# A change to a kernel

A Trainium2 kernel in raw Bass. Each change is traced through the code before it is run; then its result is given, and at the end why.

## The inputs

From the reference program:

~~~python
D_MODEL = 1024
BATCH = 1
SEQ = 256
DEPTH = 1
DEC_BATCH = 8
DEC_SEQ = 1
PAST_LEN = 2048
PAGE_SIZE = 128
N_META = 16
D_POOL = D_MODEL // 2
N_POOL_GROUPS = 4
POOL_GROUP = D_POOL // N_POOL_GROUPS
POOL_WINDOWS = (2, 4, 8, 16)
POOL_BUF = max(POOL_WINDOWS) - 1
D_CONV = D_MODEL // 2
CONV_WIDTH = 3
CONV_BUF = CONV_WIDTH - 1
D_IN_PROJ = D_POOL + 3 * D_CONV + 2 * D_MODEL
N_EXPERTS = 32
TOP_K = 4
D_FF = D_MODEL
SWIGLU_LIMIT = 7.0
SWIGLU_ALPHA = 1.702
MOE_BLOCK = 128
RMS_EPS = 1e-5
kernel_name = 'hybrid_pool_shortconv_moe_step'
_drawn_inputs = setup_inputs
def setup_inputs(seed: int = 0) -> dict:
    key = jax.random.key(seed)
    ks = jax.random.split(key, 24)
    n = jax.random.normal
    f32 = jnp.float32
    return {
        'x_prompt': n(ks[0], (BATCH, SEQ, D_MODEL), f32),
        'x_sample': n(ks[1], (DEC_BATCH, DEC_SEQ, D_MODEL), f32),
        'state_pool': n(ks[2], (DEPTH, DEC_BATCH, POOL_BUF, D_POOL), f32),
        'state_conv': n(ks[3], (DEPTH, DEC_BATCH, CONV_BUF, D_CONV), f32),
        'meta_tokens': n(ks[4], (N_META, D_MODEL), f32),
        'g_mix': 1.0 + 0.01 * n(ks[5], (DEPTH, D_MODEL), f32),
        'w_in': n(ks[6], (DEPTH, D_MODEL, D_IN_PROJ), f32) * D_MODEL ** -0.5,
        'w_pool_grp': n(ks[7], (DEPTH, N_POOL_GROUPS, POOL_GROUP, POOL_GROUP), f32) * POOL_GROUP ** -0.5,
        'pool_scale': 1.0 + 0.02 * n(ks[8], (DEPTH, D_POOL), f32),
        'w_pool_up': n(ks[9], (DEPTH, D_POOL, D_MODEL), f32) * D_POOL ** -0.5,
        'w_conv': n(ks[10], (DEPTH, CONV_WIDTH, D_CONV), f32) * CONV_WIDTH ** -0.5,
        'w_conv_out': n(ks[11], (DEPTH, D_CONV, D_MODEL), f32) * D_CONV ** -0.5,
        'w_o': n(ks[12], (DEPTH, D_MODEL, D_MODEL), f32) * D_MODEL ** -0.5,
        'g_ffn': 1.0 + 0.01 * n(ks[13], (DEPTH, D_MODEL), f32),
        'w_router': n(ks[14], (DEPTH, D_MODEL, N_EXPERTS), f32) * D_MODEL ** -0.5,
        'b_router': 0.01 * n(ks[15], (DEPTH, N_EXPERTS), f32),
        'w_gu': n(ks[16], (DEPTH, N_EXPERTS, D_MODEL, 2 * D_FF), f32) * D_MODEL ** -0.5,
        'b_gu': 0.01 * n(ks[17], (DEPTH, N_EXPERTS, 2 * D_FF), f32),
        'w_down': n(ks[18], (DEPTH, N_EXPERTS, D_FF, D_MODEL), f32) * D_FF ** -0.5,
        'b_down': 0.01 * n(ks[19], (DEPTH, N_EXPERTS, D_MODEL), f32),
        'g_final': 1.0 + 0.01 * n(ks[20], (D_MODEL,), f32),
    }
def setup_inputs(seed=0):
    import zlib
    import numpy as np
    out = dict(_drawn_inputs(seed))
    spreads = {}
    factors = {'b_gu': 8.0, 'b_down': 8.0, 'g_final': 5.868}
    for name, (base, spread) in spreads.items():
        noise = np.random.default_rng([zlib.crc32(name.encode()), seed]).standard_normal(out[name].shape)
        drawn = base * np.exp(spread * noise) if base else spread * noise
        out[name] = __import__('jax').numpy.asarray(drawn.astype(out[name].dtype))
    for name, factor in factors.items():
        out[name] = (out[name] * factor).astype(out[name].dtype)
    return out
~~~

## The kernel

This version passes the check below. Parts that the changes do not touch are left out, as marked.

~~~python
from contextlib import ExitStack
import concourse.bass as bass
from concourse import mybir
ALU = mybir.AluOpType
ACT = mybir.ActivationFunctionType
AXX = mybir.AxisListType.X
F32 = mybir.dt.float32
F32R = mybir.dt.float32r
BF16 = mybir.dt.bfloat16
I32 = mybir.dt.int32
U32 = mybir.dt.uint32
P = 128
D = 1024
KT = D // P
HALF = 512
CH = HALF // P
META, PROMPT, SAMPLE = 16, 256, 8
TOK = PROMPT + SAMPLE
COLS = META + TOK
NT = 3
WINDOWS = (2, 4, 8, 16)
PBUF, CBUF, CW = 15, 2, 3
E, TOPK = 32, 4
SLOTS = 64
ROUNDS = -(-TOK // SLOTS)
ITEMS = ROUNDS * E
LIMIT, ALPHA, EPS = 7.0, 1.702, 1e-5
PARTS_AT = (0, 32, 64)
ORDER = (2, 0, 1)
BD_AT = (32, 64, 96)
AHEAD = 6
WIN_SLOTS = 6
LAST_BANKS = (6, 0, 2)
# ... lines 34 to 44 stand in the diff
          w_pool_up, w_conv, w_conv_out, w_o, g_ffn, w_router, b_router, w_gu, b_gu, w_down, b_down, g_final,
          y_prompt, y_sample, new_pool_prompt, new_conv_prompt, new_pool_sample, new_conv_sample):
    with ExitStack() as ctx:
        def sb(name, shape, dt=F32):
            return ctx.enter_context(nc.sbuf_tensor(name, shape, dt))
        def sem(name):
            return ctx.enter_context(nc.semaphore(name))
        with nc.sbuf_tensor("win_low", [P, WIN_SLOTS, 2 * D], F32R) as win_low, \
                nc.sbuf_tensor("win_high", [P, 2, 2 * D], F32R) as win_high, \
                nc.sbuf_tensor("h_high", [P, KT, COLS], F32R) as h_high, \
                nc.sbuf_tensor("values", [P, 10880 - KT * COLS], F32), \
                nc.sbuf_tensor("cb_high", [P, CH, TOK], F32R) as cb_high, \
                nc.sbuf_tensor("pa_low", [P, CH, TOK], F32R) as pa_low, \
                nc.sbuf_tensor("cb_low", [P, CH, TOK], F32R) as cb_low, \
                nc.sbuf_tensor("between", [P, 14336 - 10880 - 3 * CH * TOK], F32), \
                nc.sbuf_tensor("pa_high", [P, CH, TOK], F32R) as pa_high, \
                nc.sbuf_tensor("end_of_ring", [P, 8 * 2 * D - 14336 - CH * TOK], F32), \
                nc.sbuf_tensor("h_low", [P, KT, COLS], F32R) as h_low, \
                nc.sbuf_tensor("rest_of_half", [P, CH * D - KT * COLS], F32), \
                nc.sbuf_tensor("pool_low", [P, CH, D], F32R) as pool_low:
            pass
        with nc.sbuf_tensor("first_slots", [P, 4, 2 * D], F32), \
                nc.sbuf_tensor("wo_high_1", [P, KT, HALF], F32R) as wo_high_1, \
                nc.sbuf_tensor("wo_low_1", [P, KT, HALF], F32R) as wo_low_1, \
                nc.sbuf_tensor("second_slots", [P, 7, 2 * D], F32), \
                nc.sbuf_tensor("m_low", [P, KT, PROMPT], F32R) as m_low, \
                nc.sbuf_tensor("wo_low_0", [P, KT, HALF], F32R) as wo_low_0, \
                nc.sbuf_tensor("wo_high_0", [P, KT, HALF], F32R) as wo_high_0:
# ... lines 73 to 76 left out
        with nc.sbuf_tensor("m_high", [P, 7, HALF], F32R) as m_high:
            pass
        XP = sb("XP", [P, 7, D], BF16)
# ... lines 80 to 97 left out
        with nc.sbuf_tensor("rest_high", [P, HALF], F32) as rest_high, \
                nc.sbuf_tensor("rest_low", [P, HALF], F32) as rest_low:
            pass
        y_high = sb("y_high", [P, HALF], F32R)
        y_low = sb("y_low", [P, HALF], F32R)
# ... lines 103 to 107 left out
        PS = ctx.enter_context(nc.psum_tensor("PS", [P, 8, HALF], F32))
        hgu = work[:, 0:1024]
        sig = work[:, 1024:1536]
        act_last = work[:, HALF:2 * HALF].rearrange("p (j h s) -> p j h s", j=CH, h=2)
# ... lines 112 to 141 left out
        samp_second = sb("samp_second", [SAMPLE, D], BF16)
# ... lines 143 to 148 left out
        rests = {(2, 0): rest_high[:], (2, 1): rest_low[:],
# ... lines 150 to 159 left out
        below_small = sb("below_small", [P, P], BF16)
# ... lines 161 to 180 left out
        pool_high = by_rows(win_low[:, 4:6, :])
        conv_out = by_rows(gu_ring[:, 0:2, :])
        conv_low = by_rows(win_low[:, 0:2, :])
        conv_high = by_rows(win_low[:, 2:4, :])
        win_landed = [sem(f"win_landed{s}") for s in range(WIN_SLOTS)]
        x_landed = [sem(f"x_landed{t}") for t in range(NT)]
        gmix_landed = sem("gmix_landed")
        rows_landed = sem("rows_landed")
        grp_landed = sem("grp_landed")
        up_landed = sem("up_landed")
        convout_landed = sem("convout_landed")
        wo_landed = [sem(f"wo_landed{h}") for h in range(2)]
        late_landed = sem("late_landed")
        consts = sem("consts")
        rows_turned = sem("rows_turned")
        rows_kept = sem("rows_kept")
        squared = sem("squared")
        rooted = sem("rooted")
        meaned = sem("meaned")
        normed = sem("normed")
        first_part = sem("first_part")
# ... lines 202 to 207 stand in the diff
        win_rounded = sem("win_rounded")
        win_ready = sem("win_ready")
        z_done = sem("z_done")
        z_kept = sem("z_kept")
        cv_done = sem("cv_done")
        dve = sem("dve")
        cb_ready = sem("cb_ready")
        pm_ready = sem("pm_ready")
        tails_turned = sem("tails_turned")
        tails_kept = sem("tails_kept")
        grp_done = sem("grp_done")
        pa_ready = sem("pa_ready")
        branches = sem("branches")
        up_rounded = sem("up_rounded")
        up_split = sem("up_split")
        pa_rounded = sem("pa_rounded")
        pa_split = sem("pa_split")
        cb_rounded = sem("cb_rounded")
        cb_split = sem("cb_split")
        convout_rounded = sem("convout_rounded")
        convout_split = sem("convout_split")
# ... lines 229 to 239 left out
        resid = sem("resid")
        x2_turned = sem("x2_turned")
        x2_kept = sem("x2_kept")
# ... lines 243 to 245 left out
        pick_early = sem("pick_early")
# ... lines 247 to 250 left out
        mask_ready = sem("mask_ready")
        ranks = sem("ranks")
# ... lines 253 to 303 left out
        def _(sp):
# ... lines 305 to 327 left out
            def load_wo(h):
                sp.dma_start(wo_half[h], w_o[0].rearrange("(k p) n -> p k n", p=P)[:, :, HALF * h:HALF * h + HALF]
# ... lines 330 to 339 left out
            def load_down(e, h, dynamic):
                rows = slice(HALF * h, HALF * h + HALF)
# ... lines 342 to 410 left out
            for q in range(CH):
                h, j = q // 2, 2 * (q % 2)
                sp.dma_start(down_last[:, 2 * q:2 * q + 2, :],
                             w_down[0, E - 1, HALF * h:HALF * h + HALF, :].rearrange("(p j) n -> p j n", j=CH
# ... lines 415 to 419 left out
                sp.wait_ge(fin, t + 1)
                sp.dma_start(y_prompt[0, t * P:(t + 1) * P, :], Y[:, t, :]).then_inc(stored, 16)
            sp.wait_ge(fin, 3)
            sp.dma_start(y_sample[:, 0, :], Y[0:SAMPLE, 2, :]).then_inc(stored, 16)
            sp.wait_ge(stored, 16 * 9)
        @block.gpsimd
        def _(pool):
            nc.gpsimd.memset(ident[:], 0.0).then_inc(consts, 1)
            nc.gpsimd.memset(below[:], 1.0).then_inc(consts, 1)
            nc.gpsimd.memset(table[:], -1.0).then_inc(consts, 1)
            nc.gpsimd.iota(scr_a.bitcast(I32)[:, 0:2 * SLOTS], pattern=[[0, 2], [1, SLOTS]], base=0,
                           channel_multiplier=0).then_inc(consts, 1)
            pool.wait_ge(consts, 4)
            nc.gpsimd.memset(table[:, :, NT:2 * NT], 0.0).then_inc(consts, 1)
            nc.gpsimd.affine_select(out=ident[:], in_=ident[:], compare_op=ALU.not_equal, fill=1.0, base=0,
                                    pattern=[[-1, P]], channel_multiplier=1).then_inc(consts, 1)
            nc.gpsimd.affine_select(out=below[:], in_=below[:], compare_op=ALU.is_gt, fill=0.0, base=0,
                                    pattern=[[1, P]], channel_multiplier=-1).then_inc(consts, 1)
            nc.gpsimd.tensor_copy(slot_no[:], scr_a.bitcast(I32)[:, 0:2 * SLOTS]).then_inc(consts, 1)
            for k in range(KT):
                pool.wait_ge(m_rounded, k + 1)
# ... lines 441 to 446 stand in the diff
            act.dma_start(Y[0:SAMPLE, 2, :], x_sample[:, 0, :]).then_inc(x_landed[2], 16)
            act.dma_start(Y[SAMPLE:SAMPLE + META, 2, :], meta_tokens).then_inc(x_landed[2], 16)
            nc.scalar.preload_act_table(ACT.Sqrt)
            def sum_squares(t, rows, squares):
                nc.scalar.activation(squares, Y[rows, t, :], ACT.Square,
                                     accum_out=stat[rows, 0, t:t + 1]).then_inc(squared, 1)
            act.wait_ge(dve, 3)
            for t in range(NT):
                rows = slice(0, P if t < 2 else SAMPLE + META)
                act.wait_ge(x_landed[t], 16 if t < 2 else 32)
                sum_squares(t, rows, XN1[rows, t, :])
                act.wait_ge(squared, t + 1)
                nc.scalar.activation(stat[rows, 2, t:t + 1], stat[rows, 0, t:t + 1], ACT.Sqrt, scale=1.0 / D,
                                     bias=eps[rows, :]).then_inc(rooted, 1)
            def by_chunk(block, half):
                return block.rearrange("p (k n) -> p k n", k=KT)[:, :, P * half:P * half + P]
            def round_half(half):
                act.wait_ge(win_landed[0], 16)
                nc.scalar.activation(by_chunk(win_high[:, 0, :], half), by_chunk(gu_ring[:, 0, :], half),
                                     ACT.Copy).then_inc(win_rounded, 1)
            def round_block(b):
# ... lines 468 to 480 left out
            def keep_z(n):
                if n < 12:
                    dst, cols = ((uT, COLS), (cT, COLS), (bT, TOK))[n // 4]
                    act.wait_ge(z_done, n + 1)
                    nc.scalar.activation(dst[:, n % 4, :], PS[:, n % 4, 0:cols], ACT.Copy).then_inc(z_kept, 1)
# ... lines 486 to 558 left out
            def root(n, t, squares):
                rows = slice(0, P if t < 2 else SAMPLE)
# ... lines 561 to 563 left out
            def half_squares(n, t, h):
                rows = slice(0, P if t < 2 else SAMPLE)
                if h:
                    act.wait_ge(meaned, 1 + ORDER.index(t))
                nc.scalar.activation(junk[rows, 0:HALF], Y[rows, t, HALF * h:HALF * h + HALF], ACT.Square,
                                     accum_out=stat[rows, 0, t:t + 1]).then_inc(squared, 1)
                if h:
                    act.wait_ge(squared, NT + n + 1)
                    nc.scalar.activation(stat[rows, 2, t:t + 1], stat[rows, 0, t:t + 1], ACT.Sqrt, scale=1.0 / D,
                                         bias=stat[rows, 1, t:t + 1]).then_inc(rooted, 1)
            def part(n, t, h):
                rows = slice(0, P if t < 2 else SAMPLE)
                cols = slice(HALF * h, HALF * h + HALF)
                dst = XP[:, t, cols] if t < 2 else XP[0:SAMPLE, 6, cols]
                nc.scalar.activation(dst, Y[rows, t, cols], ACT.Copy, scale=stat[rows, 3, t:t + 1]
                                     ).then_inc(first_part, 1)
            def next_part(n, t, h):
                rows = slice(0, P if t < 2 else SAMPLE)
                cols = slice(HALF * h, HALF * h + HALF)
                dst = XP[:, 2 + t, cols] if t < 2 else XP[PARTS_AT[1]:PARTS_AT[1] + SAMPLE, 6, cols]
                nc.scalar.activation(dst, rests[(t, h)][rows, :], ACT.Copy).then_inc(second_part, 1)
            def keep_turned(n, t, h):
                act.wait_ge(x2_turned, n + 1)
                if t < 2:
                    nc.scalar.activation(x2T[:, CH * h:CH * h + CH, P * t:P * t + P],
                                         PS[:, TURN_BANKS[t][h], :].rearrange("p (k t) -> p k t", k=CH),
                                         ACT.Copy).then_inc(x2_kept, 1)
                else:
                    nc.scalar.activation(x2T[:, :, 2 * P:TOK],
                                         PS[:, 4, 0:KT * SAMPLE].rearrange("p (k t) -> p k t", k=KT),
                                         ACT.Copy).then_inc(x2_kept, 1)
            act.wait_ge(resid, 1)
            for h in range(2):
                half_squares(h, 2, h)
            keep_turned(0, 2, None)
            act.wait_ge(resid, 2)
            half_squares(2, 0, 0)
            act.wait_ge(resid, 3)
            half_squares(3, 1, 0)
# ... lines 603 to 619 stand in the diff
            act.wait_ge(resid, 5)
            half_squares(5, 1, 1)
            act.wait_ge(normed, 6)
            for h in range(2):
                part(4 + h, 1, h)
            for h in range(2):
                act.wait_ge(first_rest, 5 + h)
                next_part(4 + h, 1, h)
            act.wait_ge(shifted, 1)
            nc.scalar.activation(ex, ex, ACT.Exp).then_inc(exped, 1)
            def back(i, way=spread, gate=slot_gate, bank=4):
                act.wait_ge(spread_turned, i + 1)
                nc.scalar.activation(way[:].rearrange("p t s -> p (t s)"), PS[:, bank, 0:NT * P],
                                     ACT.Copy).then_inc(spread_ready, 1)
                nc.scalar.activation(gate[:], PS[:, bank, NT * P:NT * P + 1], ACT.Copy).then_inc(spread_ready, 1)
            def high(i, gate=slot_gate, bank=4):
                act.wait_ge(down_used, 4 * i + 4)
                act.wait_ge(spread_ready, 2 * i + 2)
                nc.scalar.activation(y_high[:], PS[:, bank, :], ACT.Copy, scale=gate[:]).then_inc(high_ready, 1)
            def sigmoid(i):
                act.wait_ge(g_ready, i + 1)
                nc.scalar.activation(sig, hgu[:, 0:HALF], ACT.Sigmoid, scale=ALPHA).then_inc(sig_ready, 1)
            def keep_gate(i, first, before=0):
# ... lines 643 to 647 left out
                nc.scalar.activation(hgu[:, 0:HALF], PS[:, 0, :], ACT.Copy).then_inc(gate_kept, 1)
# ... lines 649 to 656 left out
            for t in range(NT):
                cols = P if t < 2 else SAMPLE
                nc.scalar.activation(GT[t][:, 0:cols], PS[0:E, 4, P * t:P * t + cols], ACT.Copy).then_inc(gt_kept, 1)
# ... lines 660 to 676 left out
        def _(pe):
# ... lines 678 to 683 left out
            for t in range(NT):
                pe.wait_ge(normed, 1 + t)
# ... lines 686 to 693 left out
            def turn_small_rows():
# ... lines 695 to 701 left out
                for c in range(16):
                    cols = bgu_rows[:, HALF * (c // CH):HALF * (c // CH) + HALF].rearrange("e (p j) -> e j p", j=CH)
                    last = nc.tensor.transpose(PS[:, 5, E * c:E * c + E], cols[:, c % CH, :], ident[0:E, 0:E])
# ... lines 705 to 713 left out
            for n in range(NCHUNK):
# ... lines 715 to 720 left out
                w_high, w_low = (part.rearrange("p (k n) -> p k n", k=KT)
                                 for part in (win_high[:, b % 2, :], win_low[:, b % WIN_SLOTS, :]))
                parts = ((w_high, h_high), (w_high, h_low), (w_low, h_high))
                def product(k, part, first, final):
                    w, h = parts[part]
                    return mm(PS[:, n % 4, 0:COLS - lo], w[:, k, P * (n % 2):P * (n % 2) + P], h[:, k, lo:COLS],
                              start=first, stop=final)
                if n < 2:
                    for part in range(3):
                        pe.wait_ge(*((win_rounded, n + 1), (h_ready, 6), (win_ready, n + 1))[part])
                        if part == 0:
                            pe.wait_ge(h_rounded, 6)
                        for k in range(KT):
                            last = product(k, part, k == 0 and part == 0, k == KT - 1 and part == 2)
                else:
                    pe.wait_ge(win_ready, b + 2)
                    for k in range(KT):
                        for part in range(3):
                            last = product(k, part, k == 0 and part == 0, k == KT - 1 and part == 2)
# ... lines 740 to 758 left out
            def branch(n, m, weights, values):
                parts = tuple(zip(weights, values))
                for k in range(CH):
                    for part, (w, x) in enumerate(parts):
                        last = mm(PS[:, 4 + n % 4, 0:TOK], w[:, k, P * m:P * m + P], x[:, k, :],
                                  start=(k == 0 and part == 0), stop=(k == CH - 1 and part == 2))
# ... lines 765 to 819 left out
            def count(at, lhsT, t, start, stop):
                return mm(PS[:, RANK_BANKS[at] if at < NT else COUNT_BANK, E * at:E * at + E], lhsT, mask_small[:, t, :], start=start, stop=stop)
            def fill(n):
                for _ in range(n):
                    mm(PS[:, 3, :], ones[:], XP[:, 0, 0:HALF], start=True, stop=True)
# ... lines 825 to 833 left out
                              stop=(k == KT - 1))
            last.then_inc(wo_done, 1)
            out_highs(1, 0)
            out_highs(0, 1)
            pe.wait_ge(resid, 1)
            turn_samples()
            out_lows(0, 0)
            out_lows(1, 0)
            pe.wait_ge(wr_ready, 1)
            pe.wait_ge(x2_kept, 1)
            route_rows(2)
            out_lows(0, 1)
            out_highs(1, 1, range(0, 2))
            pe.wait_ge(resid, 2)
            turn_rows(0, 0)
            out_highs(1, 1, range(2, 4))
            pe.wait_ge(resid, 3)
            turn_rows(1, 0)
            out_highs(1, 1, range(4, 6))
            pe.wait_ge(resid, 4)
            turn_rows(0, 1)
# ... lines 855 to 875 stand in the diff
                m, q = divmod(k, 2)
                for n, (part, t) in enumerate(parts):
                    last = mm(PS[:, 5, SLOTS * k:SLOTS * k + SLOTS],
# ... lines 879 to 889 stand in the diff
                last = count(3, ones[:], t, n == 0, n == NT - 1)
            last.then_inc(counted, 1)
            pe.wait_ge(pick_ready, 1)
            for k in range(KT):
                last = mm(PS[:, 5, SLOTS * k:SLOTS * k + SLOTS], by_row(P, 1, k), pick_first[:], start=False,
                          stop=(k == KT - 1))
            last.then_inc(gathered, 1)
            fill(2)
            def turn_gates():
                pe.wait_ge(mask_ready, 4)
                for t in range(NT):
                    rows = P if t < 2 else SAMPLE
                    last = nc.tensor.transpose(PS[0:E, 4, P * t:P * t + rows], G[0:rows, t, :], ident[0:rows, 0:rows])
                last.then_inc(gt_turned, 1)
            def gather():
                for k in range(KT):
                    last = gather_parts(k, ((0, 0), (2, 0), (4, 0), (1, 1), (3, 1), (5, 1), (6, 2)), True, True)
                last.then_inc(gathered, 1)
            def scatter(t, way=spread, bank=6, bias=False):
                halves = [(h, slice(SLOTS * h, SLOTS * h + SLOTS)) for h in range(2)]
                if bias:
                    for h, _ in halves:
                        mm(PS[:, bank + h, :], GT[t], bdown_rows[t][:, HALF * h:HALF * h + HALF],
# ... lines 913 to 923 left out
            def gate_up(i, u, landed, two_before, bias=None):
                pe.wait_ge(xg_ready, i + 1)
                for k in range(KT):
# ... lines 927 to 929 left out
                    for b in range(2):
                        for h in range(2):
                            last = mm(PS[SLOTS * h:SLOTS * h + SLOTS, b, :], XgT[:, k, :],
                                      w[:, D * b + HALF * h:D * b + HALF * h + HALF],
# ... lines 934 to 945 left out
            def down(i, weights=down_ring, landed=None, bank=4, before=None, acts=actT[:]):
                pe.wait_ge(spread_ready, 2 * i + 2)
                pe.wait_ge(act_ready, i + 1)
                for f in range(KT):
# ... lines 950 to 953 left out
                    for h in range(2):
                        last = mm(PS[SLOTS * h:SLOTS * h + SLOTS, bank, :], acts[:, f % 4, f // 4, :],
                                  weights[:, f, HALF * h:HALF * h + HALF], start=(f == 0), stop=(f == KT - 1))
# ... lines 957 to 960 left out
                            pe.wait_ge(low_ready, before + 1)
                        scatter(f // 2, spread, LAST_BANKS[f // 2])
            def turn(i):
                pe.wait_ge(gate_kept, i + 1)
                by_j = hgu.rearrange("s (b p j) -> s b j p", b=2, j=CH)
                for j in range(CH):
                    last = nc.tensor.transpose(PS[:, 2, P * j:P * j + P], by_j[:, 0, j, :], ident[:])
                last.then_inc(gate_turned, 1)
                pe.wait_ge(up_kept, i + 1)
                for j in range(CH):
                    last = nc.tensor.transpose(PS[:, 3, P * j:P * j + P], by_j[:, 1, j, :], ident[:])
                last.then_inc(up_turned, 1)
            def item(i, u, landed, before=None, two_before=None, bias=None):
                gate_up(i, u, landed, two_before, bias)
                if before is not None:
                    way_back(before)
                pe.wait_ge(pick_ready, i + 2)
                gather()
                if before is not None:
                    down(before)
                turn(i)
# ... lines 982 to 988 stand in the diff
            pe.wait_ge(more_ready, 1)
            more = pe.value_load(more_sb[0:1, 0:1], min_val=0, max_val=ROUNDS - 1)
            with pe.Fori(0, more * (E // 2) + (E // 2 - 3)) as pair:
                item(2 * pair + 2, 0, 16 * pair + 48, 2 * pair + 1, 2 * pair)
                item(2 * pair + 3, 1, 16 * pair + 48, 2 * pair + 2, 2 * pair + 1)
            def from_end(n):
                return more * E + (E - n)
            last, before, two_before = from_end(1), from_end(2), from_end(3)
            landed = more * (8 * E) + (8 * E + 16)
            pe.wait_ge(gt_kept, NT + 1)
            pe.wait_ge(late_landed, 80)
            item(from_end(4), 0, more * (8 * E) + 8 * E, from_end(5), from_end(6), bias=0)
            item(two_before, 1, more * (8 * E) + 8 * E, from_end(4), from_end(5), bias=1)
            item(before, 0, landed, two_before, from_end(4), bias=2)
            gate_up(last, 1, landed, two_before)
            way_back(before)
            turn(last)
            down(before)
            way_back(last, 5)
            pe.wait_ge(added, more * (3 * E) + (3 * (E - 3) + 4))
# ... lines 1009 to 1014 left out
        def _(v):
            tt, ts, stt = nc.vector.tensor_tensor, nc.vector.tensor_scalar, nc.vector.scalar_tensor_tensor
            count = [0]
            def step(ins):
                count[0] += 1
                ins.then_inc(dve, 1)
                v.wait_ge(dve, count[0])
            def mark(ins):
                count[0] += 1
                ins.then_inc(dve, 1)
            def done():
                v.wait_ge(dve, count[0])
# ... lines 1027 to 1029 left out
            mark(nc.vector.memset(XP[:, 6, :], 0.0))
# ... lines 1031 to 1041 left out
            def rstd(n, tiles):
                ts(stat[:, 1, tiles], stat[:, 0, tiles], 1.0 / D, EPS, ALU.mult, ALU.add).then_inc(meaned, 1)
                v.wait_ge(rooted, n + 1)
                step(nc.vector.reciprocal(stat[:, 3, tiles], stat[:, 2, tiles]))
            done()
            for t in range(NT):
                rows = slice(0, P if t < 2 else SAMPLE + META)
                v.wait_ge(rooted, t + 1)
                step(nc.vector.reciprocal(stat[rows, 3, t:t + 1], stat[rows, 2, t:t + 1]))
                if t == 0:
                    v.wait_ge(gmix_landed, 16)
                stt(XN1[rows, t, :], Y[rows, t, :], stat[rows, 3, t:t + 1], g_mix_all[rows, :], ALU.mult,
                    ALU.mult).then_inc(normed, 1)
            def by_chunk(block, half):
                return block.rearrange("p (k n) -> p k n", k=KT)[:, :, P * half:P * half + P]
            def low_half(half):
                v.wait_ge(win_rounded, half + 1)
                tt(by_chunk(win_low[:, 0, :], half), by_chunk(gu_ring[:, 0, :], half),
                   by_chunk(win_high[:, 0, :], half).bitcast(F32), ALU.subtract).then_inc(win_ready, 1)
            def low_block(b):
                v.wait_ge(win_rounded, b + 2)
                tt(win_low[:, b % WIN_SLOTS, :], gu_ring[:, b % WIN_SLOTS, :],
                   win_high[:, b % 2, :].bitcast(F32), ALU.subtract).then_inc(win_ready, 1)
            for n, (turned, high, rest) in enumerate(zip(turned_pieces(), h_pieces(h_high), h_pieces(h_low))):
                v.wait_ge(h_rounded, n + 1 if n < 4 else 6)
                tt(rest, turned, high.bitcast(F32), ALU.subtract).then_inc(h_ready, 1)
# ... lines 1068 to 1070 left out
            def up_rest(half):
                v.wait_ge(up_rounded, half + 1)
                rows = slice(2 * half, 2 * half + 2)
                tt(pool_low[:, rows, :], pool_up[:, rows, :], pool_high[:, rows, :].bitcast(F32), ALU.subtract
                   ).then_inc(up_split, 1)
            def convout_rest(half):
                v.wait_ge(convout_rounded, half + 1)
                rows = slice(2 * half, 2 * half + 2)
                tt(conv_low[:, rows, :], conv_out[:, rows, :], conv_high[:, rows, :].bitcast(F32), ALU.subtract
                   ).then_inc(convout_split, 1)
            end = META + PROMPT
            def pooling(g, w):
                src, span, bufs = uT[:, g, :], 1, [scr_a, scr_b]
                while span < w:
                    dst = bufs[0]
                    lo = 2 * span - 1
                    step(tt(dst[:, lo:end], src[:, lo:end], src[:, lo - span:end - span], ALU.add))
                    src, span, bufs = dst, 2 * span, bufs[::-1]
                step(stt(pmT[:, g, 0:PROMPT], src[:, META:end], 1.0 / w, uT[:, g, META:end], ALU.mult,
                         ALU.subtract))
                step(nc.vector.tensor_reduce(scr_a[:, 0:SAMPLE], poolT[:, g, :, PBUF + 1 - w:PBUF], AXX, ALU.add))
                step(tt(scr_a[:, 0:SAMPLE], scr_a[:, 0:SAMPLE], uT[:, g, end:COLS], ALU.add))
                stt(pmT[:, g, PROMPT:TOK], scr_a[:, 0:SAMPLE], 1.0 / w, uT[:, g, end:COLS], ALU.mult,
                    ALU.subtract).then_inc(pm_ready, 1)
                v.wait_ge(pm_ready, g + 1)
            def gated_value(c):
                v.wait_ge(z_done, 13 + c)
                tt(cvT[:, c, :], PS[:, c, 0:COLS], cT[:, c, :], ALU.mult).then_inc(cv_done, 1)
            def convolution(c):
# ... lines 1100 to 1104 left out
                step(ts(accs, convT[:, c, :, 0], tap[0], None, ALU.mult))
                mark(stt(acc, cv[:, META - 1:end - 1], tap[1], acc, ALU.mult, ALU.add))
                step(stt(accs, convT[:, c, :, 1], tap[1], accs, ALU.mult, ALU.add))
                mark(stt(acc, cv[:, META:end], tap[2], acc, ALU.mult, ALU.add))
                step(stt(accs, cv[:, end:COLS], tap[2], accs, ALU.mult, ALU.add))
                tt(cbT[:, c, :], scr_a[:, 0:TOK], bT[:, c, :], ALU.mult).then_inc(cb_ready, 1)
                v.wait_ge(cb_ready, c + 1)
            for b in range(NCHUNK // 2):
# ... lines 1113 to 1132 left out
                if b == 13:
                    v.wait_ge(pa_rounded, 1)
                    tt(pa_low[:], paT, pa_high[:].bitcast(F32), ALU.subtract).then_inc(pa_split, 1)
                    up_rest(1)
                    v.wait_ge(cb_rounded, 1)
                    tt(cb_low[:], cbT, cb_high[:].bitcast(F32), ALU.subtract).then_inc(cb_split, 1)
            v.wait_ge(z_kept, 28)
            for m in range(KT):
                v.wait_ge(pooled, m + 1)
                tt(gatesT[:, m, :], PS[:, 4 + m % 4, 0:TOK], gatesT[:, m, :], ALU.mult).then_inc(gated, 1)
                if m in (1, 3):
                    convout_rest(m // 2)
            for m in range(KT):
                v.wait_ge(branches, m + 1)
                v.wait_ge(gated, m + 1)
                step(tt(scr_a[:, 0:TOK], PS[:, 4 + m % 4, 0:TOK], gatesT[:, KT + m, :], ALU.mult))
                tt(mT[:, m, :], gatesT[:, m, 0:PROMPT], scr_a[:, 0:PROMPT], ALU.add).then_inc(summed, 1)
                tt(mT_samp[:, m, :], gatesT[:, m, PROMPT:TOK], scr_a[:, PROMPT:TOK], ALU.add).then_inc(mixed, 1)
                v.wait_ge(mixed, m + 1)
            mark(nc.vector.memset(ones[:], 1.0))
            mark(nc.vector.tensor_copy(below_small[:], below[:]))
# ... lines 1154 to 1162 left out
            tt(wr[:], wr[:], g_ffn_cols.unsqueeze(2).to_broadcast([P, KT, E]), ALU.mult).then_inc(wr_ready, 1)
            done()
            def wo_rest(h, j):
                v.wait_ge(wo_done, 1)
                v.wait_ge(wo_rounded, 2 * h + j + 1)
                ks = slice(4 * j, 4 * j + 4)
                tt(wo_low[h][:, ks, :], wo_half[h][:, ks, :], wo_high[h][:, ks, :].bitcast(F32), ALU.subtract
                   ).then_inc(wo_split, 1)
            def residual(t, h):
                if t < 2:
                    v.wait_ge(wo_done, 2 * h + t + 2)
                    cols = slice(HALF * h, HALF * h + HALF)
                    tt(Y[:, t, cols], PS[:, 2 * t + h, :], Y[:, t, cols], ALU.add).then_inc(resid, 1)
                else:
                    v.wait_ge(samp_staged, 4)
                    tt(Y[0:SAMPLE, 2, :], samp_stage, Y[0:SAMPLE, 2, :], ALU.add).then_inc(resid, 1)
            def half_mean(n, t):
                rows = slice(0, P if t < 2 else SAMPLE)
                v.wait_ge(squared, NT + (1, 3, 4)[n])
                ts(stat[rows, 1, t:t + 1], stat[rows, 0, t:t + 1], 1.0 / D, EPS, ALU.mult, ALU.add).then_inc(meaned, 1)
            def norm(n, t):
                rows = slice(0, P if t < 2 else SAMPLE)
                v.wait_ge(rooted, 4 + n)
                nc.vector.reciprocal(stat[rows, 3, t:t + 1], stat[rows, 2, t:t + 1]).then_inc(normed, 1)
                v.wait_ge(normed, 4 + n)
            def keep_rest(n, t, h):
                rows = slice(0, P if t < 2 else SAMPLE)
                cols = slice(HALF * h, HALF * h + HALF)
                src = XP[:, t, cols] if t < 2 else XP[0:SAMPLE, 6, cols]
                v.wait_ge(first_part, n + 1)
# ... lines 1193 to 1208 stand in the diff
                step(stt(logits[rows, t, 0:E], PS[rows, LOGIT_BANKS[t], E * t:E * t + E], stat[rows, 3, t:t + 1], br_all[rows, :],
                         ALU.mult, ALU.add))
                step(nc.vector.max(sought[rows, t, :], logits[rows, t, 0:E]))
                step(nc.vector.memset(sought[rows, t, TOPK:8], MARK))
                step(nc.vector.match_replace(others[rows, t, :], sought[rows, t, :], logits[rows, t, :], GONE))
                tt(mask_small[rows, t, :], others[rows, t, 0:E], logits[rows, t, 0:E], ALU.not_equal
                   ).then_inc(mask_ready, 1)
            def place(t):
                rows = slice(0, P if t < 2 else SAMPLE)
                step(stt(pos1[rows, t, :], PS[rows, RANK_BANKS[t], E * t:E * t + E], 1.0, mask_small[rows, t, :], ALU.add, ALU.mult))
                step(ts(table[rows, 0:E, t], pos1[rows, t, :], -1.0, None, ALU.add))
                if t == 2:
                    for at in PARTS_AT[1:]:
                        mark(nc.vector.tensor_copy(table[at:at + SAMPLE, 0:E, NT - 1], table[0:SAMPLE, 0:E, NT - 1]))
                    done()
            def first_pick(t, n):
                v.wait_ge(ranks, n)
                if t == 2:
                    place(2)
                    return tt(pick[:, 2, :], slot_no[:, 0:SLOTS], table[:, 0, 2:3].to_broadcast([P, SLOTS]), ALU.is_equal)
                return stt(pick[:, t, :], slot_no[:, 0:SLOTS], PS[:, RANK_BANKS[t], E * t:E * t + 1],
                           mask_small[:, t, 0:1].to_broadcast([P, SLOTS]), ALU.is_equal, ALU.mult)
            wo_rest(0, 0)
            wo_rest(0, 1)
            residual(2, None)
            half_mean(0, 2)
            wo_rest(1, 0)
            wo_rest(1, 1)
            norm(0, 2)
            residual(0, 0)
            half_mean(1, 0)
            residual(1, 0)
            half_mean(2, 1)
            top_mask(0, 2)
            residual(0, 1)
# ... lines 1244 to 1264 stand in the diff
            tt(first_scale[:], mask_small[:, 1, 0:1], stat[:, 3, 1:2], ALU.mult).then_inc(scale_ready, 1)
            v.wait_ge(scale_ready, 1)
            v.wait_ge(ranks, 3)
            stt(pick_first[:], slot_no[:, 0:SLOTS], PS[:, RANK_BANKS[1], E:E + 1],
                first_scale[:].to_broadcast([P, SLOTS]), ALU.is_equal, ALU.mult).then_inc(pick_ready, 1)
            def keep_gathered(count):
                v.wait_ge(gathered, count)
                tt(XgT[:], PS[:, 5, :].rearrange("p (k s) -> p k s", k=KT),
                   g_ffn_cols.unsqueeze(2).to_broadcast([P, KT, SLOTS]), ALU.mult).then_inc(xg_ready, 1)
            tt(ex, logits[:, :, 0:E], sought[:, :, 0:1].to_broadcast([P, NT, E]), ALU.subtract).then_inc(shifted, 1)
            keep_rest(4, 1, 0)
            keep_rest(5, 1, 1)
            keep_gathered(1)
            place(0)
            place(1)
            def fill_slots(r):
                step(ts(table[:, E * r:E * r + E, 0:NT].rearrange("p e t -> p t e"), pos1, -1.0 - SLOTS * r, None,
                        ALU.add))
                for at in PARTS_AT[1:]:
                    mark(nc.vector.tensor_copy(table[at:at + SAMPLE, E * r:E * r + E, NT - 1],
                                               table[0:SAMPLE, E * r:E * r + E, NT - 1]))
                done()
            def make_pick(i):
# ... lines 1288 to 1292 left out
                tt(pick[:], slot_no[:, 0:SLOTS].unsqueeze(1).to_broadcast([P, NT, SLOTS]),
                   cur[:].unsqueeze(2).to_broadcast([P, NT, SLOTS]), ALU.is_equal).then_inc(pick_ready, 1)
            def make_twice(i):
# ... lines 1296 to 1299 left out
                tt(pick_twice[:], slot_no[:].unsqueeze(1).to_broadcast([P, NT, 2 * SLOTS]),
# ... lines 1301 to 1303 left out
            for h in range(2):
                keep_third(4 + h, 1, h)
            v.wait_ge(exped, 1)
            step(tt(ex, ex, mask_small[:], ALU.mult))
            step(nc.vector.tensor_reduce(exs, ex, AXX, ALU.add))
            step(ts(exs, exs, 0.5, None, ALU.max))
            step(nc.vector.reciprocal(exs, exs))
            tt(G, ex, exs.unsqueeze(2).to_broadcast([P, NT, E]), ALU.mult).then_inc(mask_ready, 1)
            v.wait_ge(mask_ready, 4)
            for r in range(ROUNDS):
                if r:
                    fill_slots(r)
                for t in range(NT):
                    rows = slice(0, P if t < 2 else SAMPLE)
# ... lines 1318 to 1320 left out
            step(nc.vector.tensor_reduce(most, PS[:, COUNT_BANK, NT * E:NT * E + E], AXX, ALU.max))
            step(tt(over, bounds, most.to_broadcast([P, ROUNDS - 1]), ALU.is_lt))
            step(nc.vector.tensor_reduce(most, over, AXX, ALU.add))
# ... lines 1324 to 1327 left out
            def add_rows(i, t, bank=6):
                rows = slice(0, P if t < 2 else SAMPLE)
                v.wait_ge(scattered, 3 * i + (t + 1))
                tt(Y[rows, t, :].rearrange("p (h n) -> p h n", h=2), PS[rows, bank:bank + 2, :],
                   Y[rows, t, :].rearrange("p (h n) -> p h n", h=2), ALU.add).then_inc(added, 1)
            gate, up = hgu[:, 0:HALF], hgu[:, HALF:2 * HALF]
            def biased(b, e):
                bias = bias_gu[:, e, b, :, :].rearrange("p j h -> p (j h)") if type(e) is int else \
                    bias_gu[:, bass.ds(e, 1), b, :, :].rearrange("p a j h -> p (a j h)")
                tt(hgu[:, HALF * b:HALF * b + HALF].rearrange("p (c s) -> p c s", s=SLOTS),
                   PS[:, 2 + b, :].rearrange("p (c s) -> p c s", s=SLOTS),
                   bias.unsqueeze(2).to_broadcast([P, 8, SLOTS]), ALU.add).then_inc((g_biased, u_biased)[b], 1)
            def swiglu(i, e, acts=actT[:]):
# ... lines 1341 to 1353 left out
                tt(acts.rearrange("p j h s -> p (j h s)"), up, sig, ALU.mult).then_inc(act_ready, 1)
            def low_part(i, gate=slot_gate, bank=4):
                v.wait_ge(high_ready, i + 1)
                stt(y_low[:], PS[:, bank, :], gate[:], y_high[:].bitcast(F32), ALU.mult,
                    ALU.subtract).then_inc(low_ready, 1)
# ... lines 1359 to 1394 left out
            for t in range(NT):
                rows = slice(0, P if t < 2 else SAMPLE)
                v.wait_ge(squared, 3 * NT + t + 1)
                rstd(6 + t, slice(t, t + 1))
# ... lines 1399 to 1403 left out
_OUTS = [((1, PROMPT, D), 'float32'), ((SAMPLE, 1, D), 'float32'), ((1, 1, PBUF, HALF), 'float32'),
         ((1, 1, CBUF, HALF), 'float32'), ((1, SAMPLE, PBUF, HALF), 'float32'), ((1, SAMPLE, CBUF, HALF), 'float32')]
# ... lines 1406 to 1422 left out
~~~

## The check

Each version is built for the chip and then run in the instruction-level simulator with its race detector on. The run must end, and the outputs must be finite and agree with the reference within bounds. A version can fail by a data race, a semaphore race, a deadlock, NaN or inf, wrong values, a read of memory that it has not written, or a refusal by the build. The simulator fills memory that was never written with NaN and refuses most reads of bytes that still belong to an earlier tile.

## Change 1, to the kernel above

~~~diff
--- before.py
+++ after.py
@@ -34,11 +34,11 @@
 NCHUNK = 32
 WARM = (16, 2, 2, 6)
 EW = E + 8 - TOPK
-FILL = (4, 6)
+FILL = 2
 MARK = -1e38
 GONE = -3e38
 LOGIT_BANKS = (1, 2, 4)
-RANK_BANKS = (6, 4, 6)
+RANK_BANKS = (6, 4, 0)
 COUNT_BANK = 7
 TURN_BANKS = ((5, 6), (7, 0))
 def build(nc, x_prompt, x_sample, state_pool, state_conv, meta_tokens, g_mix, w_in, w_pool_grp, pool_scale,
@@ -202,6 +202,8 @@
         first_rest = sem("first_rest")
         second_part = sem("second_part")
         third_part = sem("third_part")
+        samp_moved = sem("samp_moved")
+        samp_third = sem("samp_third")
         x_turned = sem("x_turned")
         h_rounded = sem("h_rounded")
         h_ready = sem("h_ready")
@@ -441,6 +443,16 @@
                 nc.gpsimd.tensor_tensor(out=m_low[:, k, :].rearrange("p (t n) -> p t n", t=2),
                                         in0=mT[:, k, :].rearrange("p (t n) -> p t n", t=2),
                                         in1=m_high_of(k).bitcast(F32), op=ALU.subtract).then_inc(m_split, 1)
+            for h in range(2):
+                cols = slice(HALF * h, HALF * h + HALF)
+                pool.wait_ge(second_part, h + 1)
+                nc.gpsimd.tensor_copy(samp_second[:, cols], XP[PARTS_AT[1]:PARTS_AT[1] + SAMPLE, 6, cols]
+                                      ).then_inc(samp_moved, 1)
+                pool.wait_ge(samp_moved, h + 1)
+                pool.wait_ge(first_rest, h + 1)
+                nc.gpsimd.tensor_tensor(out=XP[PARTS_AT[2]:PARTS_AT[2] + SAMPLE, 6, cols],
+                                        in0=rests[(2, h)][0:SAMPLE, :], in1=samp_second[:, cols], op=ALU.subtract
+                                        ).then_inc(samp_third, 1)
         @block.scalar
         def _(act):
             act.dma_start(Y[:, 1, :], x_prompt[0, P:2 * P, :]).then_inc(x_landed[1], 16)
@@ -603,17 +615,17 @@
             act.wait_ge(normed, 4)
             for h in range(2):
                 part(h, 2, h)
+            act.wait_ge(resid, 4)
+            half_squares(4, 0, 1)
             keep_turned(1, 0, 0)
             keep_turned(2, 1, 0)
+            act.wait_ge(normed, 5)
+            part(2, 0, 0)
+            part(3, 0, 1)
+            keep_turned(3, 0, 1)
             for h in range(2):
                 act.wait_ge(first_rest, h + 1)
                 next_part(h, 2, h)
-            act.wait_ge(resid, 4)
-            half_squares(4, 0, 1)
-            keep_turned(3, 0, 1)
-            act.wait_ge(normed, 5)
-            part(2, 0, 0)
-            part(3, 0, 1)
             for h in range(2):
                 act.wait_ge(first_rest, 3 + h)
                 next_part(2 + h, 0, h)
@@ -855,21 +867,22 @@
             pe.wait_ge(x2_kept, 2)
             route_rows(0, range(0, 4))
             out_highs(1, 1, range(6, 8)).then_inc(wo_high_read, 1)
+            pe.wait_ge(mask_ready, 1)
+            count(2, below_small[:], 2, True, True).then_inc(ranks, 1)
             out_lows(1, 1, range(0, 4))
             pe.wait_ge(x2_kept, 4)
-            pe.wait_ge(mask_ready, 1)
-            count(2, below_small[:], 2, True, True).then_inc(ranks, 1)
             route_rows(0, range(4, 8))
             out_lows(1, 1, range(4, 8))
             route_rows(1, range(0, 4))
             pe.wait_ge(resid, 5)
+            pe.wait_ge(pick_early, 1)
             turn_rows(1, 1)
             pe.wait_ge(mask_ready, 2)
             count(0, ones[:], 2, True, False)
             count(0, below_small[:], 0, False, True).then_inc(ranks, 1)
             count(1, ones[:], 2, True, False)
             count(1, ones[:], 0, False, False)
-            fill(FILL[0])
+            fill(FILL)
             pe.wait_ge(x2_last_kept, 1)
             route_rows(1, range(4, 8))
             def gather_parts(k, parts, first, final):
@@ -879,11 +892,11 @@
                               XP[:, part, 2 * P * m:2 * P * m + 2 * P].rearrange("t (p r) -> t r p", r=2)[:, q, :],
                               pick[:, t, :], start=(first and n == 0), stop=(final and n == len(parts) - 1))
                 return last
-            pe.wait_ge(third_part, 4)
+            pe.wait_ge(samp_third, 2)
+            pe.wait_ge(third_part, 2)
             pe.wait_ge(pick_early, 2)
             for k in range(KT):
                 gather_parts(k, ((0, 0), (2, 0), (4, 0), (6, 2)), k == 0, False)
-            fill(FILL[1])
             pe.wait_ge(mask_ready, 3)
             count(1, below_small[:], 1, False, True).then_inc(ranks, 1)
             for n, t in enumerate(ORDER):
@@ -982,7 +995,7 @@
             gate_up(0, 0, 32, None)
             turn_gates()
             pe.wait_ge(pick_ready, 2)
-            pe.wait_ge(third_part, 6)
+            pe.wait_ge(third_part, 4)
             gather()
             turn(0)
             item(1, 1, 32, 0)
@@ -1193,16 +1206,10 @@
                 stt(rests[(t, h)][rows, :], Y[rows, t, cols], stat[rows, 3, t:t + 1], src, ALU.mult, ALU.subtract
                     ).then_inc(first_rest, 1)
             def keep_third(n, t, h):
-                rows = slice(0, P if t < 2 else SAMPLE)
                 cols = slice(HALF * h, HALF * h + HALF)
                 v.wait_ge(second_part, n + 1)
                 v.wait_ge(first_rest, n + 1)
-                if t < 2:
-                    tt(XP[:, 4 + t, cols], rests[(t, h)], XP[:, 2 + t, cols], ALU.subtract).then_inc(third_part, 1)
-                else:
-                    step(nc.vector.tensor_copy(samp_second[:, cols], XP[PARTS_AT[1]:PARTS_AT[1] + SAMPLE, 6, cols]))
-                    tt(XP[PARTS_AT[2]:PARTS_AT[2] + SAMPLE, 6, cols], rests[(t, h)][rows, :], samp_second[:, cols],
-                       ALU.subtract).then_inc(third_part, 1)
+                tt(XP[:, 4 + t, cols], rests[(t, h)], XP[:, 2 + t, cols], ALU.subtract).then_inc(third_part, 1)
             def top_mask(n, t):
                 rows = slice(0, P if t < 2 else SAMPLE)
                 v.wait_ge(logits_done, n + 1)
@@ -1244,21 +1251,19 @@
             for h in range(2):
                 keep_rest(h, 2, h)
             norm(1, 0)
+            keep_rest(2, 0, 0)
+            keep_rest(3, 0, 1)
             v.wait_ge(mask_ready, 1)
             first_pick(2, 1).then_inc(pick_early, 1)
-            keep_rest(2, 0, 0)
-            keep_rest(3, 0, 1)
             top_mask(1, 0)
             residual(1, 1)
-            for h in range(2):
-                keep_third(h, 2, h)
+            keep_third(2, 0, 0)
             v.wait_ge(x2_turned, 5)
             nc.vector.tensor_copy(x2T[:, CH:KT, P:2 * P], PS[:, TURN_BANKS[1][1], :].rearrange("p (k t) -> p k t", k=CH)
                                   ).then_inc(x2_last_kept, 1)
             v.wait_ge(mask_ready, 2)
             first_pick(0, 2).then_inc(pick_early, 1)
-            for h in range(2):
-                keep_third(2 + h, 0, h)
+            keep_third(3, 0, 1)
             norm(2, 1)
             top_mask(2, 1)
             v.wait_ge(mask_ready, 3)
~~~

### Trace

1. The diff, in order.
   - `FILL` becomes 2; `RANK_BANKS[2]` moves from bank 6 to bank 0.
   - New semaphores `samp_moved` and `samp_third`.
   - Pool copies `XP[32:40, 6]` to `samp_second` and writes `XP[64:72, 6]`.
   - ACT: `half_squares(4, 0, 1)`, both parts of tile 0 and `keep_turned(3, 0, 1)` move ahead of the sample `next_part` calls.
   - PE: `count(2)` moves up, a `pick_early` 1 wait stands before `turn_rows(1, 1)`, fills shrink, the gather waits for `samp_third` 2 and `third_part` 2, and a later wait falls from 6 to 4.
   - DVE: `keep_third` loses its sample branch; `keep_rest(2)` and `keep_rest(3)` move before the first pick; `keep_third(2)` and `keep_third(3)` are separated.

2. Does bank 0 hold live data at `count(2)`? It writes columns 64..95. `residual(0, 0)` reads bank 0 and makes `resid` 2; PE has already waited for `resid` 4. Logits use banks 1, 2, 4 and the open output group of tile 1, half 1 uses bank 3. `start=True` therefore clears bits of no open printed group. The next bank 0 writer is `turn_rows(1, 1)`.

3. Can that transpose collide with `place(2)`? DVE waits for `ranks` 1, reads `PS[0:8, 0, 64:96]` in a `step`, finishes the table copies, then increments `pick_early`. PE waits for `pick_early` 1 before the transpose. That wait orders the pair, but the wait for `resid` 5 just before it already closes the collision: `residual(1, 1)` comes after `place(2)` on DVE. DVE's later copy of bank 0 waits for `x2_turned` 5. `place(0)` and `place(1)` read banks 6 and 4 only.

4. Bank 6 still carries `turn_rows(0, 1)`. Its reader is `keep_turned(3, 0, 1)`, giving `x2_kept` 4, which PE awaits before `count(0)` starts that bank. The moved `count(2)` no longer touches bank 6, so losing the earlier `x2_kept` 4 wait does not matter to it.

5. Do the reordered queues form a cycle? ACT after the sample parts waits for `resid` 4. DVE reaches it through `top_mask(0, 2)`, needing `logits_done` 1, which PE's `route_rows(2)` supplies after `x2_kept` 1. `half_squares(4, 0, 1)` needs `meaned` 2: `half_mean(1, 0)` waits for `squared` 6, made by `half_squares(2, 0, 0)`. It then raises `squared` to 8 and `rooted` to 5. `norm(1, 0)` waits for `rooted` 5 and makes `normed` 5. The preceding sample `keep_rest` calls need `first_part` 1 and 2, issued before ACT's `resid` 4 wait.

6. Next ACT copies at `x2_turned` 2 and 3, writes `first_part` 3 and 4 after `normed` 5, and copies at `x2_turned` 4. PE produces these turns after `resid` 2, 3 and 4. DVE's moved `keep_rest(2)` and `(3)` need exactly `first_part` 3 and 4. PE's `mask_ready` 1 comes before `residual(0, 1)` on DVE, so `count(2)` and `ranks` 1 follow. Then `x2_kept` 4 admits the second half of routing, DVE gets `logits_done` 2, `residual(1, 1)` makes `resid` 5, and `pick_early` 1 is already reached. No cycle appears.

7. Thirds: ACT raises `second_part` to 1, 2 for samples and 3, 4 for tile 0. `keep_third(2)` waits for 3 and makes `third_part` 1; `keep_third(3)` waits for 4 and makes 2; the last two make 3 and 4. PE waits for 2 then 4, matching. All increments of each of these two semaphores come from one engine's compute instructions, so different increments cannot meet the same wait.

8. Pool, h=0: `second_part` 1 guards its read of `XP[32:40, 6, 0:512]`. It writes `samp_second[0:8, 0:512]`; `samp_moved` 1 orders the cross-core read, as the Trainium skill's GPSIMD page requires. `first_rest` 1 guards the high rest. h=1 repeats with values 2 and columns 512..1023. Operands are all SBUF, inputs start at partition 0 and output at 64. The Trainium skill gives no prohibition on this dtype mix, and the replaced subtraction had the same shapes. PE waits for both increments before gathering part 6.

9. Who initialises and later overwrites these bytes? DVE zeroed all of `XP[:, 6, :]` early, and `first_rest` reaches Pool from later DVE work, whose dependency chain passes the normalisation. Rest storage overlays `y_high` and `y_low`. Pool's reads are ordered before `samp_third` 2, then PE's gather and much later item work. Even a rest buffer reused at `keep_rest(4)` is behind `ranks` 3, issued by PE after `samp_third` 2. That closes the reuse path.

10. `XP` and `m_high` both occupy 14336 bytes per partition and are allocated from the same released position. Could early XP writes hit a PE operand? `part(2)` now follows `x2_turned` 3 rather than 4, while `out_highs(1, 1)` is still running. Tile 0 high products are complete at `resid` 4. Whether tile 1 shares XP rows 0 or 2 depends on `m_high_of`, which is left out. The old `part(2)` already preceded any proof that k=6,7 had been read, so row 0 cannot have held those safely. Row 2 formerly had the stronger `ranks` 1 order through `keep_rest(2)`; now it has `x2_turned` 4. The printed lines establish no overlap.

11. The same caveat covers `rests[(0, h)]`: its storage is left out, and its write loses the preceding `ranks` 1 order. It does not alias the sample rests needed by thirds, since the old code wrote tile 0 rests before consuming sample rests. No printed PE reader names it.

12. Does `fill(2)` read a ready `XP[:, 0, 0:512]`? `mask_ready` 2 follows DVE's `keep_rest(2)`, which waited for `first_part` 3. Bank 3 is free at `resid` 5. The removed fills only discarded results. Removed `step` calls used a Python-counted semaphore; later printed steps count themselves correctly.

13. Forecast: the riskiest printed access is the transpose into bank 0 after the rank read, closed by `pe.wait_ge(pick_early, 1)`. Sample gathering is closed by `samp_third` 2. The remaining risk is a data race through omitted aliases of tile 0 rests or `m_high`. The printed dependencies support a pass.

Verdict before the run: it passes the check (chance of passing: 74 in 100).

### Result

The version passed the check. It also gave the right result on a Trainium2 chip.

## Why change 1 passed

A near version failed with a data race:

~~~text
PsumBankConflict: PSUM bank conflict (core 0): PE WRITE(PS) and the earlier Activation READ(PS) both use PSUM bank 6, partitions 0-31, and nothing orders them: the earlier instruction is Activation instruction #111 and engine PE is only synchronized with Activation instructions through #107.
Prior Instruction I-796 : ACT Activation wait:S[x2_turned]>=4 out=[dt.float32@work_set+1056:[[2112, 128], [264, 4], [1, 128]]] in=[dt.float32@PS_set+3072:[[4096, 128], [1, 512]], 0, 1, 0] func=ActivationFunctionType.Copy  update:S[x2_kept]++1
[cut]
~~~

From that version to this one:

~~~diff
--- before.py
+++ after.py
@@ -39,5 +39,5 @@
 GONE = -3e38
 LOGIT_BANKS = (1, 2, 4)
-RANK_BANKS = (6, 4, 6)
+RANK_BANKS = (6, 4, 0)
 COUNT_BANK = 7
 TURN_BANKS = ((5, 6), (7, 0))
@@ -876,4 +876,5 @@
             route_rows(1, range(0, 4))
             pe.wait_ge(resid, 5)
+            pe.wait_ge(pick_early, 1)
             turn_rows(1, 1)
             pe.wait_ge(mask_ready, 2)
~~~

The easiest place to break is the early `count(2, below_small[:], 2, True, True)`, which now stands before `pe.wait_ge(x2_kept, 4)`. In the near version `RANK_BANKS[2]` was 6. ACT's `keep_turned(3, 0, 1)` reads bank 6 as `TURN_BANKS[0][1]`. The message shows that read as I-796: `wait:S[x2_turned]>=4`, input offset 3072, which is 6 × 512 elements, and `update:S[x2_kept]++1`. The PE writer is not named; it is likely `count(2)`, since it is issued before PE waits for that fourth increment.

`RANK_BANKS = (6, 4, 0)` moves this write to bank 0. There `residual(0, 0)` has finished reading, because PE has waited for `resid` 4. The later bank 6 count, `count(0, ...)`, comes after `pe.wait_ge(x2_kept, 4)`.

Bank 0 is also `TURN_BANKS[1][1]`, so `turn_rows(1, 1)` must not overwrite the ranks while `place(2)` reads them. DVE increments `pick_early` only after `place(2)`, so `pe.wait_ge(pick_early, 1)` orders that pair, but `pe.wait_ge(resid, 5)` just before it already closes it, since `residual(1, 1)` comes after `place(2)` on DVE. Dropping this wait alone is not run.

The deciding rule is in the PSUM page and the message: two engines on one bank and quadrant need an order, whatever the columns. The chip result is a separate run.

The trace in hindsight. Steps 2 to 4 decided it: bank 0 is free at `resid` 4, the rank read is ordered before `turn_rows(1, 1)`, and the early count no longer touches bank 6.

Step 8 is false in "`samp_moved` 1 orders the cross-core read". The copy's operands start at partitions 32 and 0 and span 8 partitions. The subtraction's operands start at 0, 0 and 64 and span 8. Counted from each start, all fall to core 0, so no other core's output is read. The wait does order the pair.

Steps 10 and 11 rested on left-out lines, `m_high_of` and the storage of the tile 0 rests. The simulator pass settles those doubts for the checker: no race was reported there.

To carry over. When a PE write to PSUM is moved ahead of a wait, check that its bank's last reader is ordered before it. If its bank is changed instead, check the next writer of the new bank against the engine that reads the result.
